# A change to a kernel

A Trainium2 kernel in Tile for eight cores. Each change is traced through the code before it is run; then its result is given, and at the end why.

## The inputs

From the reference program:

~~~python
D_MODEL = 1024
BATCH = 1
SEQ = 1024
DEPTH = 1
GRID_W = 64
CTX_LEN = 256
D_POOL = 1024
POOL_GROUPS = 4
POOL_WINDOWS = (2, 4, 8, 16)
POOL_GW = D_POOL // POOL_GROUPS
D_LRU = 1024
LRU_BLOCKS = 8
LRU_BW = D_LRU // LRU_BLOCKS
LRU_CONV_W = 4
LRU_C = 8.0
D_FF = 3 * D_MODEL
FFN_CONV_W = 3
N_MOD = 6
EPS = 1e-6
D_IN = D_POOL + 2 * D_LRU + 2 * D_MODEL
SPLITS = (D_POOL, D_POOL + D_LRU, D_POOL + 2 * D_LRU, D_POOL + 2 * D_LRU + D_MODEL)
kernel_name = 'hybrid_pool_rglru_convffn_dit_block'
_drawn_inputs = setup_float32
def setup_float32(seed: int = 0) -> dict:
    key = jax.random.key(0)
    ks = jax.random.split(key, 32)
    f32 = jnp.float32
    def nrm(k, shape, scale):
        return jax.random.normal(k, shape, f32) * scale
    p_lam = jax.random.uniform(ks[19], (DEPTH, 2, D_LRU), f32, 0.9, 0.999)
    return {
        'x': nrm(ks[0], (BATCH, SEQ, D_MODEL), 1.0),
        'c': nrm(ks[1], (BATCH, D_MODEL), 1.0),
        'ctx': nrm(ks[2], (BATCH, CTX_LEN, D_MODEL), 1.0),
        'c_ctx': nrm(ks[3], (D_MODEL,), 1.0),
        'w_mod': nrm(ks[4], (DEPTH, D_MODEL, N_MOD * D_MODEL), D_MODEL ** -0.5),
        'b_mod': nrm(ks[5], (DEPTH, N_MOD * D_MODEL), 0.01),
        'g_pre_mix': 1.0 + nrm(ks[6], (DEPTH, D_MODEL), 0.05),
        'g_post_mix': 1.0 + nrm(ks[7], (DEPTH, D_MODEL), 0.05),
        'g_pre_ffn': 1.0 + nrm(ks[8], (DEPTH, D_MODEL), 0.05),
        'g_post_ffn': 1.0 + nrm(ks[9], (DEPTH, D_MODEL), 0.05),
        'w_in': nrm(ks[10], (DEPTH, D_MODEL, D_IN), D_MODEL ** -0.5),
        'pool_w': nrm(ks[11], (DEPTH, POOL_GROUPS, POOL_GW, POOL_GW), POOL_GW ** -0.5),
        'pool_scale': 1.0 + nrm(ks[12], (DEPTH, D_POOL), 0.1),
        'lru_conv_w': nrm(ks[13], (DEPTH, LRU_CONV_W, D_LRU), LRU_CONV_W ** -0.5),
        'lru_conv_b': nrm(ks[14], (DEPTH, D_LRU), 0.01),
        'lru_wa': nrm(ks[15], (DEPTH, 2, LRU_BLOCKS, LRU_BW, LRU_BW), LRU_BW ** -0.5),
        'lru_ba': nrm(ks[16], (DEPTH, 2, D_LRU), 0.01),
        'lru_wx': nrm(ks[17], (DEPTH, 2, LRU_BLOCKS, LRU_BW, LRU_BW), LRU_BW ** -0.5),
        'lru_bx': nrm(ks[18], (DEPTH, 2, D_LRU), 0.01),
        'lru_lambda': jnp.log(p_lam) - jnp.log1p(-p_lam),
        'w_proj_pool': nrm(ks[20], (DEPTH, D_POOL, D_MODEL), D_POOL ** -0.5),
        'w_proj_lru': nrm(ks[21], (DEPTH, D_LRU, D_MODEL), D_LRU ** -0.5),
        'w_out': nrm(ks[22], (DEPTH, D_MODEL, D_MODEL), D_MODEL ** -0.5),
        'w_up': nrm(ks[23], (DEPTH, D_MODEL, 2 * D_FF), D_MODEL ** -0.5),
        'ffn_conv_w': nrm(ks[24], (DEPTH, FFN_CONV_W, FFN_CONV_W, 1, D_FF), 1.0 / FFN_CONV_W),
        'ffn_conv_b': nrm(ks[25], (DEPTH, D_FF), 0.01),
        'w_down': nrm(ks[26], (DEPTH, D_FF, D_MODEL), D_FF ** -0.5),
    }
def setup_float32(seed=0):
    import zlib
    import numpy as np
    out = dict(_drawn_inputs(seed))
    spreads = {}
    factors = {'ctx': 22.851,
     'b_mod': 3.164,
     'lru_conv_b': 6.088,
     'lru_ba': 64.0,
     'lru_bx': 39.628,
     'ffn_conv_b': 8.0}
    for name, (base, spread) in spreads.items():
        noise = np.random.default_rng([zlib.crc32(name.encode()), seed]).standard_normal(out[name].shape)
        drawn = base * np.exp(spread * noise) if base else spread * noise
        out[name] = __import__('jax').numpy.asarray(drawn.astype(out[name].dtype))
    for name, factor in factors.items():
        out[name] = (out[name] * factor).astype(out[name].dtype)
    return out
def setup_inputs():
    return {k: jnp.asarray(v).astype(jnp.bfloat16) for k, v in setup_float32(0).items()}
~~~

## The kernel

This version passes the check below. Parts that the changes do not touch are left out, as marked.

~~~python
import numpy as np
import ml_dtypes
import concourse.bass as bass
from concourse import mybir
from concourse.replica_groups import logical_to_physical_core_id, get_dma_mask_from_physical, CoreAddress
BF = mybir.dt.bfloat16
F32 = mybir.dt.float32
AF = mybir.ActivationFunctionType
OP = mybir.AluOpType
ET = mybir.EngineType
GROUPS = [list(range(8))]
ALL = ("core_a", "core_b", "hbm")
def input_shard_spec():
    return {
# ... lines 15 to 23 left out
        "ffn_conv_w": (None, None, None, None, ALL),
        "ffn_conv_b": (None, ALL),
    }
def pool_factors():
    facs = []
    for w in (2, 4, 8, 16):
# ... lines 30 to 38 left out
        rr = np.stack([r[:, 2 * t + p // 64].T for t in range(8)], axis=1)
        cc = c[:, p % 64].T
        facs.append(np.concatenate([rr.reshape(128, 128), cc], axis=1))
    return np.stack(facs).astype(np.float32)
class Arena:
    def __init__(self, pool):
        self.pool, self.taken = pool, []
    def __call__(self, name, shape, dtype, first, last):
        size = int(np.prod(shape[1:])) * (4 if dtype == F32 else 2)
        size = (size + 31) // 32 * 32
        at = 0
        live = sorted((o, o + s) for o, s, f, l in self.taken if not (l < first or f > last))
# ... lines 51 to 54 left out
        self.taken.append((at, size, first, last))
        return self.pool.tile(shape, dtype, name=name, offset=at)
    def top(self):
        return max(o + s for o, s, _, _ in self.taken)
def kernel(tc, ins, outs):
    nc = tc.nc
    out = outs[0]
    eye = np.eye(128)
    ident_d = nc.inline_tensor(np.stack([eye, -eye]).astype(ml_dtypes.bfloat16), name="ident_c")
# ... lines 64 to 70 stand in the diff
            uid[0] += 1
            n = banks * (512 if dtype == F32 else 1024)
            return pp.tile([128, n], dtype, name=f"ps{uid[0]}", offset=bank * 2048)
        def small(name, shape, dtype=F32):
            return sm.tile(shape, dtype, name=name)
        def after(inst, on):
            tc.add_manual_dep(inst.ins, on.ins.name, mybir.DependencyInfo(mybir.DependencyClass.Sync, mybir.DependencyReason.DATA),
                              reason="keep the DMA queues free for the exchange")
            return inst
        ccol = small("ccol", [128, 16], BF)
        xown = small("xown", [128, 1024], BF)
        cown = small("cown", [32, 1024], BF)
        ident2 = small("ident2", [128, 2, 128], BF)
        ident, nident = ident2[:, 0, :], ident2[:, 1, :]
        with nc.allow_non_contiguous_dma("two vectors of 1024 as columns"):
            nc.sync.dma_start(out=ccol[:, 0:8], in_=ins["c"][0].rearrange("(k p) -> p k", p=128))
            nc.sync.dma_start(out=ccol[:, 8:16], in_=ins["c_ctx"][:].rearrange("(k p) -> p k", p=128))
        nc.scalar.dma_start(out=cown[:], in_=ins["ctx"][0])
        nc.scalar.dma_start(out=xown[:], in_=ins["x"][0])
        pid = nc.sync.partition_id()
        wmod1 = A("wmod1", [128, 8, 256], BF, 0, 0)
        w_mod_v = ins["w_mod"][0].rearrange("(k p) c -> p k c", p=128)
        nc.sync.dma_start(out=wmod1[:], in_=w_mod_v[:, :, bass.ds(pid * 256, 256)])
# ... lines 94 to 96 left out
        rows = {}
        nrow = {0: 0, 1: 0}
        def vrow(eng, which, key, ap, n):
            at = nrow[which]
            rows[key] = (which, at)
            eng.dma_start(out=(st_a, st_b)[which][at:at + n, :], in_=ap)
            nrow[which] += n
        vrow(nc.sync, 0, "b_mod1", ins["b_mod"][0, bass.ds(pid * 256, 256)].rearrange("(k p) -> k p", p=128), 2)
        vrow(nc.gpsimd, 0, "g_pre_mix", ins["g_pre_mix"][0].rearrange("(k p) -> k p", p=128), 8)
        vrow(nc.gpsimd, 0, "lam", ins["lru_lambda"][0], 2)
        vrow(nc.gpsimd, 0, "conv_w", ins["lru_conv_w"][0], 4)
        vrow(nc.gpsimd, 0, "conv_b", ins["lru_conv_b"][:, :], 1)
        vrow(nc.gpsimd, 0, "ba", ins["lru_ba"][0], 2)
        vrow(nc.gpsimd, 0, "bx", ins["lru_bx"][0], 2)
        win = [A(f"win{b}", [128, 8, 128], BF, 0, 2) for b in range(3)]
        wing = A("wing", [128, 8, 256], BF, 0, 2)
        w_in_v = ins["w_in"][0].rearrange("(k p) c -> p k c", p=128)
        def load_win(b):
            return nc.sync.dma_start(out=win[b][:], in_=w_in_v[:, :, bass.ds(pid * 128 + b * 1024, 128)])
        fac = small("fac", [128, 192])
        nc.sync.dma_start(out=fac[:], in_=fac_d[bass.ds(pid // 2, 1), :, :].rearrange("g p f -> (g p) f"))
        load_win(1)
        wa = small("wa", [128, 2, 128], BF)
        wx = small("wx", [128, 2, 128], BF)
        nc.sync.dma_start(out=wa[:], in_=ins["lru_wa"][0].rearrange("s o c d -> c (s o) d"))
        nc.sync.dma_start(out=wx[:], in_=ins["lru_wx"][0].rearrange("s o c d -> c (s o) d"))
# ... lines 123 to 171 stand in the diff
                nc.tensor.matmul(pm[:, 2 * b:2 * b + 2], lhsT=wmod1[:, k, b * 128:(b + 1) * 128], rhs=csb[:, :, k],
                                 start=k == 0, stop=k == 7)
        modl1 = small("modl1", [128, 2, 2])
        nc.vector.tensor_tensor(modl1[:], pm[:, 0:4].rearrange("p (b j) -> p b j", j=2),
                                col("b_mod1", 0, 2).unsqueeze(2).to_broadcast([128, 2, 2]), OP.add)
        moda1 = small("moda1", [128, 8, 4])
        hA = [A(f"hA{i}", [128, 8, 2, 160], BF, 0, 2) for i in range(4)]
        upc = A("upc", [128, 259], BF, 1, 2)
        upx = A("upx", [128, 1027], BF, 1, 2)
        pmat = A("pmat", [128, 8, 16, 64], BF, 0, 1)
        def make_pmat(eng, t):
# ... lines 183 to 219 stand in the diff
            for q in range(n):
                d = nc.sync.dma_start(out=tile[:, q * step:(q + 1) * step], in_=src[:, q * step:(q + 1) * step])
                if len(chain) >= lag:
                    after(d, chain[-lag])
                chain.append(d)
        pw = A("pw", [128, 4, 2, 256], BF, 0, 3)
        paced(pw, ins["pool_w"][0].rearrange("g (i c) d -> c g i d", c=128), 1)
        wpp = A("wpp", [128, 8, 1024], BF, 0, 3)
# ... lines 228 to 286 stand in the diff
            if d == 0:
                parts = ((256, 0, 256), (512, 256, 512), (1024, 768, 512))
                view = p[:, 256:1536]
            else:
                parts = ((0, 256, 512), (512, 768, 512), (1024, 0, 256))
                view = p[:, 0:1280]
            for po, xo, n in parts:
                nc.tensor.matmul(p[:, po:po + n], lhsT=w[:, d, :], rhs=xc[:, xo:xo + n], start=True, stop=True)
            return view
        xcd = (xc[:, 0:1280], xc[:, 256:1536])
        a, T, a2, ti = [], [], [], []
        for d in range(2):
            a.append(A(f"a{d}", [128, 1280], F32, 1, 2))
# ... lines 300 to 380 stand in the diff
        nc.vector.tensor_tensor(send2[:], h[0][:, 256:1280], h[1][:, 0:1024], OP.add)
# ... lines 382 to 395 stand in the diff
                                 start=k == 0, stop=k == 7)
        modl2 = small("modl2", [128, 4])
        nc.vector.tensor_tensor(modl2[:], pm2[:, 0:4], col("b_mod2", 0, 4), OP.add)
        moda2 = small("moda2", [128, 8, 4])
        with tc.collective(replica_groups=GROUPS, shared_outs=[moda2[:]], sems=1) as cc:
            inc = cc.remote_dma_broadcast_einops(moda2[:], modl2[:], remote_sem=cc.sems[0], repeat="R p f -> S p R f")
# ... lines 402 to 433 stand in the diff
        def project(w, src, gate0, dst, bank):
            for half in range(2):
                p = P(bank + half)
                for j4 in range(4):
                    j = half * 4 + j4
                    for k in range(8):
                        nc.tensor.matmul(p[:, j4 * 128:(j4 + 1) * 128], lhsT=w[:, k, j * 128:(j + 1) * 128], rhs=src[:, k, :],
                                         start=k == 0, stop=k == 7)
# ... lines 442 to 453 stand in the diff
            r = small(f"r_{name}", [128, 1])
# ... lines 455 to 460 stand in the diff
            nc.vector.reciprocal(r[:], r[:])
            return r
        pmx = [P(6), P(7)]
        vg = A("vg", [128, 1024], F32, 3, 3)
# ... lines 465 to 473 stand in the diff
            nc.vector.scalar_tensor_tensor(x1[:, sl], vg[:, sl], r1[:], xown[:, sl], OP.mult, OP.add)
        r2 = part_rstd([x1[:, 0:512], x1[:, 512:1024]], 1.0 / 1024, "pre")
        nc.scalar.activation(dummy[:], eps[:], AF.Gelu_apprx_tanh)
        h2 = A("h2", [128, 1024], BF, 3, 3)
        h2T = [A(f"h2T{i}", [128, 2, 128], BF, 3, 4) for i in range(4)]
        h2A = [A(f"h2A{i}", [128, 8, 2, 128], BF, 3, 4) for i in range(4)]
        for half in range(2):
            sl = slice(half * 512, (half + 1) * 512)
            pt = P(2 + half, BF)
            nc.vector.tensor_scalar(h2[:, sl], x1[:, sl], r2[:], None, OP.mult)
            for k4 in range(4):
                k = half * 4 + k4
                nc.tensor.transpose(pt[:, k4 * 128:(k4 + 1) * 128], h2[:, k * 128:(k + 1) * 128], ident)
            for k4 in range(4):
                k = half * 4 + k4
                dst, src = h2T[k // 2][:, k % 2, :], pt[:, k4 * 128:(k4 + 1) * 128]
                if k % 2 == 0:
                    nc.vector.tensor_scalar(dst, src, sc_f[:, k:k + 1], sh2[:, k:k + 1], OP.mult, OP.add)
                else:
                    nc.scalar.activation(dst, src, AF.Identity, scale=sc_f[:, k:k + 1], bias=sh2[:, k:k + 1])
        with tc.collective(replica_groups=GROUPS, shared_outs=[t[:] for t in h2A], sems=4) as cc:
            for i in range(4):
# ... lines 496 to 505 stand in the diff
        for i in range(6):
            d = nc.sync.dma_start(out=wdn[i][:], in_=w_dn_v[:, i * 4:(i + 1) * 4, :])
            after(d, sent if i < 2 else chain[-2])
            chain.append(d)
        PE_TAPS, DVE_TAPS = (1, 4, 7), (0, 2, 3, 5, 6, 8)
        fdiag = small("fdiag", [128, 3, 3, 128], BF)
        for i, t in enumerate(PE_TAPS):
            for b in range(3):
                nc.gpsimd.tensor_scalar(fdiag[:, i, b, :], ident, col("fcw", t * 3 + b), 0.0, OP.mult, OP.add)
# ... lines 515 to 525 left out
        def up_mm(b, hh, bank):
            p = [P(bank), P(bank + 1)]
            for k in range(8):
                for half in range(2):
                    nc.tensor.matmul(p[half][:], lhsT=wup[:, k, hh, b * 128:(b + 1) * 128], rhs=h2x(k, half), start=k == 0, stop=k == 7)
            return p
        def evac_g(b, p):
            for half in range(2):
                nc.scalar.copy(gp[b][:, 1 + half * 8:9 + half * 8, 1:65], p[half][:].rearrange("p (r c) -> p r c", r=8))
        def evac_u(b, p):
            for half in range(2):
                nc.scalar.copy(us[b][:, half * 512:(half + 1) * 512], p[half][:])
        def tap(b, t, lo=0, n=16):
            return gp[b][:, lo + t // 3:lo + t // 3 + n, t % 3:t % 3 + 64]
        def conv_pe(b, bank):
            p = [P(bank), P(bank + 1)]
            for half in range(2):
                for i, t in enumerate(PE_TAPS):
                    nc.tensor.matmul(p[half][:], lhsT=fdiag[:, i, b, :], rhs=tap(b, t, half * 8, 8), start=i == 0, stop=i == 2)
            return p
        def conv_dve(b, p):
            c = cv[b % 2]
            c3 = c[:].rearrange("p (r c) -> p r c", r=16)
            for i, t in enumerate(DVE_TAPS):
                w = col("fcw", t * 3 + b)
                if i == 0:
                    for half in range(2):
                        nc.vector.scalar_tensor_tensor(c3[:, half * 8:half * 8 + 8], tap(b, t, half * 8, 8), w,
                                                       p[half][:].rearrange("p (r c) -> p r c", r=8), OP.mult, OP.add)
                else:
                    nc.vector.scalar_tensor_tensor(c3, tap(b, t), w, c3, OP.mult, OP.add)
            for half in range(2):
                sl = slice(half * 512, (half + 1) * 512)
                nc.scalar.activation(ge[b][:, sl], c[:, sl], AF.Gelu_apprx_tanh, bias=col("fcb", b))
# ... lines 560 to 562 left out
        g0 = [P(0), P(1)]
        g1 = [P(2), P(3)]
        for k in range(8):
            for b, acc in ((0, g0), (1, g1)):
                for half in range(2):
                    nc.tensor.matmul(acc[half][:], lhsT=wup[:, k, 0, b * 128:(b + 1) * 128], rhs=h2x(k, half), start=k == 0, stop=k == 7)
# ... lines 569 to 586 left out
        nc.scalar.activation(dummy[:], eps[:], AF.Sqrt)
        glu(2)
        pf = [P(4 + q) for q in range(4)]
        order = [(b, r, q) for b in range(2) for r in range(8) for q in range(4)] + [(2, r, q) for q in range(4) for r in range(8)]
        seen = [0] * 4
        for b, r, q in order:
            kt = r * 3 + b
            nc.tensor.matmul(pf[q][:, :256], lhsT=gur[b][:, r, :], rhs=wdn[kt // 4][:, kt % 4, q * 256:(q + 1) * 256],
                             start=seen[q] == 0, stop=seen[q] == 23)
# ... lines 596 to 605 stand in the diff
        with tc.collective(replica_groups=GROUPS, shared_outs=[yall[:]], sems=4) as cc:
            for arm in tc.SwitchCoreId([ET.Pool], n=128):
                rank = arm.logical % 8
                here = [logical_to_physical_core_id(arm.logical - rank + j, 0) for j in range(8)]
                masks = [get_dma_mask_from_physical(s, here[0]) for s in here]
                dst = CoreAddress.from_physical(here[0])
                for q in range(4):
                    cc.remote_dma(yall[:, q, rank, :], yb[:, q, :], remote_sem=cc.sems[q], pid=dst.pnc, routing_id=dst.rid,
                                  dma_engine_mask=masks[rank])
                if rank == 0:
                    for q in range(4):
                        cc.wait_inc(cc.sems[q], sum(bin(m).count("1") for m in masks), acquire=[yall[:, q]])
# ... lines 618 to 620 left out
~~~

## The check

Each version is built for the chip and then run in the instruction-level simulator with its race detector on. The run must end, and the outputs must be finite and agree with the reference within bounds. A version can fail by a data race, a semaphore race, a deadlock, NaN or inf, wrong values, a read of memory that it has not written, or a refusal by the build. The simulator fills memory that was never written with NaN and refuses most reads of bytes that still belong to an earlier tile. Tile gives a tile its slot at its first write; tiles of one tag take their slots in the order in which the code first writes them, while other ready work may be reordered; a deadlock over slots is found when the kernel is built. The race detector takes semaphore waits and drains, with what follows from them, as order. Queue order serves between TensorE's matmuls and transposes, except in the row-tile case below; on another engine it does not order a compute instruction's write after an earlier compute instruction's read, whatever the distance. It also counts as data races, when nothing orders them, two engines on one PSUM bank and 32-partition quadrant, reads included; two matmuls from different row tiles of one tiling mode into one bank and quadrant; and two Pool instructions in which different Q7 cores both read or both write the same 16 partitions, the cores being counted from each operand's start partition. A wait on an engine's compute instruction covers its earlier compute instructions. Most reads of SBUF or PSUM bytes last written under another tensor's name are refused, padding included.

## Change 1, to the kernel above

~~~diff
--- before.py
+++ after.py
@@ -64,7 +64,7 @@
     fac_d = nc.inline_tensor(pool_factors(), name="poolfac_c")
     with tc.sbuf_pool(name="small", bufs=1) as sm, tc.sbuf_pool(name="arena", bufs=1) as big, \
             tc.psum_pool(name="psum", bufs=1) as pp, \
-            tc.manual_schedule(engines={ET.SP, ET.Activation, ET.Pool}):
+            tc.manual_schedule():
         A = Arena(big)
         uid = [0]
         def P(bank, dtype=F32, banks=1):
@@ -123,49 +123,50 @@
         eps = small("eps", [128, 1])
         nc.vector.memset(eps[:], 1e-6)
         dummy = small("dummy", [128, 1])
-        nc.scalar.activation(dummy[:], eps[:], AF.Tanh)
-        cth = small("cth", [128, 16])
-        nc.scalar.activation(cth[:], ccol[:], AF.Tanh, scale=0.5)
         nc.scalar.activation(dummy[:], eps[:], AF.Sqrt)
-        csil = small("csil", [128, 16])
-        nc.vector.scalar_tensor_tensor(csil[:], cth[:], 1.0, ccol[:], OP.add, OP.mult)
-        csb = small("csb", [128, 2, 8], BF)
-        nc.vector.tensor_scalar(csb[:].rearrange("p a k -> p (a k)"), csil[:], 0.5, None, OP.mult)
+        vca = small("vca", [128, 21])
+        vcb = small("vcb", [128, 66])
+        def col(key, i=0, n=1):
+            which, o = rows[key]
+            return (vca, vcb)[which][:, o + i:o + i + n]
         ssq = small("ssq", [128, 2])
-        nc.vector.memset(ssq[:], 1.0)
         junk = small("junk", [128, 1024], BF)
         junka = small("junka", [128, 1024], BF)
-        nc.scalar.activation(junka[0:32, :], cown[:], AF.Square, accum_out=ssq[0:32, 1:2])
-        nc.vector.scalar_tensor_tensor(junk[:], xown[:], 1.0, xown[:], OP.mult, OP.mult, accum_out=ssq[:, 0:1])
         rstd = small("rstd", [128, 2])
-        nc.scalar.activation(rstd[:], ssq[:], AF.Sqrt, scale=1.0 / 1024, bias=eps[:])
-        nc.vector.reciprocal(rstd[:], rstd[:])
         xs = A("xs", [128, 1024], BF, 0, 0)
         cs_ = A("cs_", [32, 1024], BF, 0, 0)
         sendh = [A(f"sendh{i}", [128, 4, 160], BF, 0, 2) for i in range(2)]
+        nc.scalar.activation(junka[0:32, :], cown[:], AF.Square, accum_out=ssq[0:32, 1:2])
+        nc.vector.scalar_tensor_tensor(junk[:], xown[:], 1.0, xown[:], OP.mult, OP.mult, accum_out=ssq[:, 0:1])
+        nc.scalar.activation(rstd[:, 0:1], ssq[:, 0:1], AF.Sqrt, scale=1.0 / 1024, bias=eps[:])
+        nc.scalar.activation(rstd[0:32, 1:2], ssq[0:32, 1:2], AF.Sqrt, scale=1.0 / 1024, bias=eps[0:32, :])
+        nc.vector.reciprocal(rstd[:, 0:1], rstd[:, 0:1])
         for i in range(2):
             sl = slice(i * 512, (i + 1) * 512)
             nc.vector.tensor_scalar(xs[:, sl], xown[:, sl], rstd[:, 0:1], None, OP.mult)
-            nc.vector.tensor_scalar(cs_[:, sl], cown[:, sl], rstd[0:32, 1:2], None, OP.mult)
+        nc.vector.reciprocal(rstd[0:32, 1:2], rstd[0:32, 1:2])
+        nc.vector.tensor_scalar(cs_[:], cown[:], rstd[0:32, 1:2], None, OP.mult)
+        cth = small("cth", [128, 16])
+        nc.scalar.activation(cth[:], ccol[:], AF.Tanh, scale=0.5)
+        csil = small("csil", [128, 16])
+        csb = small("csb", [128, 2, 8], BF)
+        ptv = []
         for i in range(2):
             pt = P(3 + i, BF)
-            ptv = pt[:, 0:640].rearrange("p (k t) -> p k t", k=4)
+            ptv.append(pt[:, 0:640].rearrange("p (k t) -> p k t", k=4))
             for k in range(4):
                 kk = i * 4 + k
-                nc.tensor.transpose(ptv[:, k, 0:128], xs[:, kk * 128:(kk + 1) * 128], ident)
-                nc.tensor.transpose(ptv[:, k, 128:160], cs_[:, kk * 128:(kk + 1) * 128], ident[0:32, 0:32])
-            if i == 0:
-                nc.vector.tensor_copy(sendh[i][:], ptv)
-            else:
-                sent = nc.scalar.copy(sendh[i][:], ptv)
-        vca = small("vca", [128, 21])
-        vcb = small("vcb", [128, 66])
+                nc.tensor.transpose(ptv[i][:, k, 0:128], xs[:, kk * 128:(kk + 1) * 128], ident)
+            for k in range(4):
+                kk = i * 4 + k
+                nc.tensor.transpose(ptv[i][:, k, 128:160], cs_[:, kk * 128:(kk + 1) * 128], ident[0:32, 0:32])
+        nc.vector.tensor_copy(sendh[0][:], ptv[0])
+        sent = nc.scalar.copy(sendh[1][:], ptv[1])
+        nc.vector.scalar_tensor_tensor(csil[:], cth[:], 1.0, ccol[:], OP.add, OP.mult)
+        nc.vector.tensor_scalar(csb[:].rearrange("p a k -> p (a k)"), csil[:], 0.5, None, OP.mult)
         pva = P(1, BF)
         nc.tensor.transpose(pva[:, 0:21], st_a[:], ident[0:21, 0:21])
         nc.vector.tensor_copy(vca[:], pva[:, 0:21])
-        def col(key, i=0, n=1):
-            which, o = rows[key]
-            return (vca, vcb)[which][:, o + i:o + i + n]
         pm = P(2)
         for b in range(2):
             for k in range(8):
@@ -183,37 +184,70 @@
             eng.tensor_tensor(pmat[:, t], fac[:, 128:192].unsqueeze(1).to_broadcast([128, 16, 64]),
                               fac[:, t * 16:(t + 1) * 16].unsqueeze(2).to_broadcast([128, 16, 64]), OP.mult)
         with tc.collective(replica_groups=GROUPS, shared_outs=[moda1[:]] + [h[:] for h in hA], sems=5) as cc:
-            incs = [cc.remote_dma_broadcast_einops(moda1[:], modl1[:].rearrange("p b j -> p (b j)"), remote_sem=cc.sems[4], repeat="R p f -> S p R f")]
-            for i in range(4):
-                incs.append(cc.remote_dma_broadcast_einops(hA[i][:].rearrange("p r k t -> p r (k t)"),
-                                                           sendh[i // 2][:, (i % 2) * 2:(i % 2) * 2 + 2, :].rearrange("p k t -> p (k t)"),
-                                                           remote_sem=cc.sems[i], repeat="R p f -> S p R f"))
-            cc.wait_inc(cc.sems[4], incs[0], acquire=[moda1[:]])
+            def send_h(i):
+                return cc.remote_dma_broadcast_einops(hA[i][:].rearrange("p r k t -> p r (k t)"),
+                                                      sendh[i // 2][:, (i % 2) * 2:(i % 2) * 2 + 2, :].rearrange("p k t -> p (k t)"),
+                                                      remote_sem=cc.sems[i], repeat="R p f -> S p R f")
+            inc = send_h(0)
+            inc_m = cc.remote_dma_broadcast_einops(moda1[:], modl1[:].rearrange("p b j -> p (b j)"), remote_sem=cc.sems[4], repeat="R p f -> S p R f")
+            for i in range(1, 4):
+                send_h(i)
+            make_pmat(nc.gpsimd, 6)
+            make_pmat(nc.gpsimd, 7)
+            cc.wait_inc(cc.sems[4], inc_m, acquire=[moda1[:]])
             nc.gpsimd.memset(upc[:, 0:2], 0.0)
             nc.gpsimd.memset(upc[:, 258:259], 0.0)
             nc.gpsimd.memset(upx[:, 0:2], 0.0)
             nc.gpsimd.memset(upx[:, 1026:1027], 0.0)
-            cc.wait_inc(cc.sems[0], incs[1], acquire=[hA[0][:]])
-            make_pmat(nc.gpsimd, 7)
-            for i in range(1, 4):
-                cc.wait_inc(cc.sems[i], incs[1 + i], acquire=[hA[i][:]])
+            for i in range(4):
+                cc.wait_inc(cc.sems[i], inc, acquire=[hA[i][:]])
         mod1 = moda1[:].rearrange("p r (b j) -> p (r b) j", j=2)
+        lam = col("lam", 0, 2)
+        nlam = small("nlam", [128, 2])
+        nc.vector.tensor_scalar(nlam[:], lam, -1.0, None, OP.mult)
+        alam = small("alam", [128, 2])
+        nc.vector.tensor_tensor(alam[:], lam, nlam[:], OP.max)
+        elam = small("elam", [128, 2])
+        nc.scalar.activation(elam[:], alam[:], AF.Exp, scale=-1.0)
+        llam = small("llam", [128, 2])
+        nc.scalar.activation(llam[:], elam[:], AF.Ln, bias=1.0)
+        nc.scalar.activation(dummy[:], eps[:], AF.Tanh)
+        hba = small("hba", [128, 4])
+        nc.vector.tensor_scalar(hba[:], col("ba", 0, 4), 0.5, None, OP.mult)
+        cdiag = small("cdiag", [128, 4, 128], BF)
+        for k in range(4):
+            nc.vector.tensor_scalar(cdiag[:, k, :], ident, col("conv_w", k), None, OP.mult)
+        for t in range(3):
+            make_pmat(nc.vector, t)
+        spl = small("spl", [128, 2])
+        nc.vector.scalar_tensor_tensor(spl[:], nlam[:], 0.0, llam[:], OP.max, OP.add)
+        cs = small("cs", [128, 2])
+        nc.vector.tensor_scalar(cs[:], spl[:], -4.0, None, OP.mult)
+        ncs = small("ncs", [128, 2])
+        nc.vector.tensor_scalar(ncs[:], spl[:], 4.0, None, OP.mult)
         sc_x = small("sc_x", [128, 8])
         sc_c = small("sc_c", [128, 8])
         nc.vector.scalar_tensor_tensor(sc_x[:], mod1[:, 8:16, 0], 1.0, col("g_pre_mix", 0, 8), OP.add, OP.mult)
         nc.vector.scalar_tensor_tensor(sc_c[:], mod1[:, 8:16, 1], 1.0, col("g_pre_mix", 0, 8), OP.add, OP.mult)
         shb = small("shb", [128, 8, 2], BF)
         nc.vector.tensor_copy(shb[:], mod1[:, 0:8, :])
+        def bc(v):
+            return v.unsqueeze(2).to_broadcast([128, 8, 128])
+        w1x = A("w1x", [128, 8, 128], BF, 0, 2)
+        w1c = A("w1c", [128, 8, 128], BF, 0, 2)
+        nc.vector.tensor_tensor(w1x[:], win[1][:], bc(sc_x[:]), OP.mult)
+        nc.vector.tensor_tensor(w1c[:], win[1][:], bc(sc_c[:]), OP.mult)
+        pb = P(2)
+        for k in range(8):
+            nc.tensor.matmul(pb[:, 0:2], lhsT=win[1][:, k, :], rhs=shb[:, k, :], start=k == 0, stop=k == 7)
+        b1 = small("b1", [128, 2])
+        nc.vector.tensor_copy(b1[:], pb[:, 0:2])
+        for t in range(3, 5):
+            make_pmat(nc.vector, t)
         after(load_win(0), sent)
         nc.sync.dma_start(out=wing[:], in_=w_in_v[:, :, bass.ds(pid * 256 + 3072, 256)])
         load_win(2)
         vrow(nc.sync, 1, "b_mod2", ins["b_mod"][0, bass.ds(pid * 512 + 2048, 512)].rearrange("(k p) -> k p", p=128), 4)
-        vrow(nc.gpsimd, 1, "pool_scale", ins["pool_scale"][0].rearrange("(k p) -> k p", p=128), 8)
-        vrow(nc.gpsimd, 1, "g_post_mix", ins["g_post_mix"][0].rearrange("(k p) -> k p", p=128), 8)
-        vrow(nc.gpsimd, 1, "g_pre_ffn", ins["g_pre_ffn"][0].rearrange("(k p) -> k p", p=128), 8)
-        vrow(nc.gpsimd, 1, "g_post_ffn", ins["g_post_ffn"][0].rearrange("(k p) -> k p", p=128), 8)
-        vrow(nc.gpsimd, 1, "fcw", ins["ffn_conv_w"][0].rearrange("a b o (k p) -> (a b o k) p", p=128), 27)
-        vrow(nc.gpsimd, 1, "fcb", ins["ffn_conv_b"][0].rearrange("(k p) -> k p", p=128), 3)
         chain = []
         def paced(tile, src, n, lag=3):
             step = tile.shape[1] // n
@@ -228,59 +262,31 @@
         wpl = A("wpl", [128, 8, 1024], BF, 0, 3)
         for w, key in ((wpp, "w_proj_pool"), (wpl, "w_proj_lru")):
             paced(w, ins[key][0].rearrange("(k p) c -> p k c", p=128), 4)
-        lam = col("lam", 0, 2)
-        nlam = small("nlam", [128, 2])
-        nc.vector.tensor_scalar(nlam[:], lam, -1.0, None, OP.mult)
-        alam = small("alam", [128, 2])
-        nc.vector.tensor_tensor(alam[:], lam, nlam[:], OP.max)
-        elam = small("elam", [128, 2])
-        nc.scalar.activation(elam[:], alam[:], AF.Exp, scale=-1.0)
-        llam = small("llam", [128, 2])
-        nc.scalar.activation(llam[:], elam[:], AF.Ln, bias=1.0)
-        nc.scalar.activation(dummy[:], eps[:], AF.Tanh)
-        spl = small("spl", [128, 2])
-        nc.vector.scalar_tensor_tensor(spl[:], nlam[:], 0.0, llam[:], OP.max, OP.add)
-        cs = small("cs", [128, 2])
-        nc.vector.tensor_scalar(cs[:], spl[:], -4.0, None, OP.mult)
-        ncs = small("ncs", [128, 2])
-        nc.vector.tensor_scalar(ncs[:], spl[:], 4.0, None, OP.mult)
-        hba = small("hba", [128, 4])
-        nc.vector.tensor_scalar(hba[:], col("ba", 0, 4), 0.5, None, OP.mult)
-        cdiag = small("cdiag", [128, 4, 128], BF)
-        for k in range(4):
-            nc.vector.tensor_scalar(cdiag[:, k, :], ident, col("conv_w", k), None, OP.mult)
-        def bc(v):
-            return v.unsqueeze(2).to_broadcast([128, 8, 128])
-        w1x = A("w1x", [128, 8, 128], BF, 0, 2)
-        w1c = A("w1c", [128, 8, 128], BF, 0, 2)
-        nc.vector.tensor_tensor(w1x[:], win[1][:], bc(sc_x[:]), OP.mult)
-        nc.vector.tensor_tensor(w1c[:], win[1][:], bc(sc_c[:]), OP.mult)
-        pb = P(2)
-        for k in range(8):
-            nc.tensor.matmul(pb[:, 0:2], lhsT=win[1][:, k, :], rhs=shb[:, k, :], start=k == 0, stop=k == 7)
-        b1 = small("b1", [128, 2])
-        nc.vector.tensor_copy(b1[:], pb[:, 0:2])
+        wmod2 = A("wmod2", [128, 8, 512], BF, 2, 3)
+        paced(wmod2, w_mod_v[:, :, bass.ds(pid * 512 + 2048, 512)], 2)
+        wout = A("wout", [128, 8, 1024], BF, 2, 3)
+        w_out_v = ins["w_out"][0].rearrange("(k p) c -> p k c", p=128)
+        paced(wout[:, 0:4], w_out_v[:, 0:4], 2)
         def hx(k, half):
             return hA[k // 2][:, half * 4:half * 4 + 4, k % 2, 0:128]
         pu = [P(5), P(6), P(7)]
         for k in range(8):
+            for half in range(2):
+                nc.tensor.matmul(pu[1 + half][:], lhsT=w1x[:, k, :], rhs=hx(k, half), start=k == 0, stop=k == 7)
             nc.tensor.matmul(pu[0][:, :256], lhsT=w1c[:, k, :], rhs=hA[k // 2][:, :, k % 2, 128:160], start=k == 0, stop=k == 7)
-            for half in range(2):
-                nc.tensor.matmul(pu[1 + half][:], lhsT=w1x[:, k, :], rhs=hx(k, half), start=k == 0, stop=k == 7)
         nc.scalar.activation(upx[:, 2:514], pu[1][:], AF.Identity, bias=b1[:, 0:1])
+        nc.vector.tensor_scalar(upx[:, 514:1026], pu[2][:], b1[:, 0:1], None, OP.add)
         nc.vector.tensor_scalar(upc[:, 2:258], pu[0][:, :256], b1[:, 1:2], None, OP.add)
-        nc.vector.tensor_scalar(upx[:, 514:1026], pu[2][:], b1[:, 0:1], None, OP.add)
         xc = A("xc", [128, 1536], BF, 1, 2)
-        pcv = P(0, banks=3)
-        for k in range(4):
-            nc.tensor.matmul(pcv[:, 512:1024], lhsT=cdiag[:, k, :], rhs=upx[:, k:k + 512], start=k == 0, stop=k == 3)
-        nc.vector.tensor_scalar(xc[:, 256:768], pcv[:, 512:1024], col("conv_b"), None, OP.add)
-        for k in range(4):
-            nc.tensor.matmul(pcv[:, 256:512], lhsT=cdiag[:, k, :], rhs=upc[:, k:k + 256], start=k == 0, stop=k == 3)
-        nc.vector.tensor_scalar(xc[:, 0:256], pcv[:, 256:512], col("conv_b"), None, OP.add)
-        for k in range(4):
-            nc.tensor.matmul(pcv[:, 1024:1536], lhsT=cdiag[:, k, :], rhs=upx[:, 512 + k:1024 + k], start=k == 0, stop=k == 3)
-        nc.scalar.activation(xc[:, 768:1280], pcv[:, 1024:1536], AF.Identity, bias=col("conv_b"))
+        pcv = [P(0), P(1), P(2)]
+        for p, o, n, src in ((pcv[2], 768, 512, lambda k: upx[:, 512 + k:1024 + k]), (pcv[1], 256, 512, lambda k: upx[:, k:k + 512]),
+                             (pcv[0], 0, 256, lambda k: upc[:, k:k + 256])):
+            for k in range(4):
+                nc.tensor.matmul(p[:, :n], lhsT=cdiag[:, k, :], rhs=src(k), start=k == 0, stop=k == 3)
+            if o == 256:
+                nc.scalar.activation(xc[:, o:o + n], p[:, :n], AF.Identity, bias=col("conv_b"))
+            else:
+                nc.vector.tensor_scalar(xc[:, o:o + n], p[:, :n], col("conv_b"), None, OP.add)
         nc.gpsimd.tensor_copy(xc[:, 1280:1536], xc[:, 0:256])
         def gate(w, d, bank):
             p = P(bank, banks=3)
@@ -300,81 +306,83 @@
             T.append(A(f"T{d}", [128, 1280], BF, 1, 2))
             a2.append(A(f"a2{d}", [128, 1280], BF, 1, 2))
             ti.append(A(f"ti{d}", [128, 1280], BF, 1, 2))
-        tr = [A("tr", [128, 1280], F32, 1, 2)] * 2
-        def rgate(d, bank):
-            nc.scalar.activation(tr[d][:], gate(wa, d, bank), AF.Tanh, scale=0.5, bias=hba[:, d:d + 1])
+        tr = [A(f"tr{d}", [128, 1280], F32, 1, 2) for d in range(2)]
+        for d in range(2):
+            nc.scalar.activation(tr[d][:], gate(wa, d, 3 - 3 * d), AF.Tanh, scale=0.5, bias=hba[:, d:d + 1])
             nc.scalar.activation(a[d][:], tr[d][:], AF.Exp, scale=cs[:, d:d + 1], bias=cs[:, d:d + 1])
+        for d in range(2):
             nc.scalar.activation(T[d][:], tr[d][:], AF.Tanh, scale=ncs[:, d:d + 1], bias=ncs[:, d:d + 1])
-            nc.gpsimd.tensor_tensor(a2[d][:], a[d][:], a[d][:], OP.mult)
-            nc.vector.scalar_tensor_tensor(a2[d][:], a2[d][:], 1.0, T[d][:], OP.add, OP.mult)
-        def igate(d, bank):
-            nc.scalar.activation(ti[d][:], gate(wx, d, bank), AF.Tanh, scale=0.5, bias=hba[:, 2 + d:3 + d])
-            nc.vector.tensor_scalar(ti[d][:], ti[d][:], 1.0, None, OP.add)
-            nc.vector.tensor_tensor(ti[d][:], ti[d][:], xcd[d], OP.mult)
-        rgate(0, 3)
-        igate(0, 0)
-        rgate(1, 3)
-        igate(1, 0)
-        for d in range(2):
-            nc.scalar.activation(T[d][:], a2[d][:], AF.Sqrt, scale=0.25)
-        nc.scalar.activation(dummy[:], eps[:], AF.Gelu_apprx_tanh)
-        h = T
-        nc.vector.tensor_tensor(ti[0][:], ti[0][:], T[0][:], OP.mult)
-        nc.vector.tensor_tensor_scan(h[0][:], a[0][:], ti[0][:], 0.0, OP.mult, OP.add)
-        nc.vector.tensor_tensor(ti[1][:], ti[1][:], T[1][:], OP.mult)
-        nc.vector.tensor_tensor_scan(h[1][:, ::-1], a[1][:, ::-1], ti[1][:, ::-1], 0.0, OP.mult, OP.add)
-        for t in range(7):
-            make_pmat(nc.vector, t)
-        w0x = win[0]
-        nc.vector.tensor_tensor(w0x[:], win[0][:], bc(sc_x[:]), OP.mult)
+        pb2 = P(6)
+        for b in range(3):
+            for k in range(8):
+                lhsT = wing[:, k, b * 128:(b + 1) * 128] if b < 2 else win[2][:, k, :]
+                nc.tensor.matmul(pb2[:, b:b + 1], lhsT=lhsT, rhs=shb[:, k, 0:1], start=k == 0, stop=k == 7)
+        nc.vector.tensor_tensor(win[0][:], win[0][:], bc(sc_x[:]), OP.mult)
+        bg = small("bg", [128, 3])
+        nc.vector.tensor_scalar(bg[:, 0:2], pb2[:, 0:2], 0.5, None, OP.mult)
+        nc.vector.tensor_copy(bg[:, 2:3], pb2[:, 2:3])
+        nc.gpsimd.tensor_tensor(wing[:, :, 128:256], wing[:, :, 128:256], bc(sc_x[:]), OP.mult)
+        make_pmat(nc.vector, 5)
+        nc.vector.tensor_tensor(win[2][:], win[2][:], bc(sc_x[:]), OP.mult)
         up = A("up", [128, 8, 128], BF, 1, 1)
         for half in range(2):
-            p = P(6 + half)
+            p = P(7 - half)
             for t in range(4):
                 tt = half * 4 + t
                 for k in range(8):
                     nc.tensor.matmul(p[:, t * 128:(t + 1) * 128], lhsT=hA[k // 2][:, tt, k % 2, 0:128],
-                                     rhs=w0x[:, k, :], start=k == 0, stop=k == 7)
+                                     rhs=win[0][:, k, :], start=k == 0, stop=k == 7)
             nc.vector.tensor_copy(up[:, half * 4:(half + 1) * 4, :].rearrange("p t c -> p (t c)"), p[:])
+            nc.scalar.activation(ti[half][:], gate(wx, half, 3 - 3 * half), AF.Tanh, scale=0.5, bias=hba[:, 2 + half:3 + half])
+        for d in range(2):
+            nc.gpsimd.tensor_tensor(a2[d][:], a[d][:], a[d][:], OP.mult)
+        nc.vector.tensor_tensor(wing[:, :, 0:128], wing[:, :, 0:128], bc(sc_x[:]), OP.mult)
+        nc.vector.scalar_tensor_tensor(a2[0][:], a2[0][:], 1.0, T[0][:], OP.add, OP.mult)
         send0 = A("send0", [128, 8, 128], BF, 1, 2)
         for half in range(2):
-            p = P(6 + half)
+            p = P(7 - half)
             for t in range(8):
                 nc.tensor.matmul(p[:], lhsT=up[:, t, :], rhs=pmat[:, t, half * 8:half * 8 + 8, :], start=t == 0, stop=False)
             for t in range(4):
                 nc.tensor.matmul(p[:, t * 128:(t + 1) * 128], lhsT=up[:, half * 4 + t, :], rhs=nident, start=False, stop=t == 3)
             nc.vector.tensor_copy(send0[:, half * 4:(half + 1) * 4, :], p[:].rearrange("p (s t) -> p s t", s=4))
+            if half == 0:
+                nc.vector.tensor_scalar(ti[0][:], ti[0][:], 1.0, None, OP.add)
+                nc.vector.scalar_tensor_tensor(a2[1][:], a2[1][:], 1.0, T[1][:], OP.add, OP.mult)
+        nc.vector.tensor_tensor(ti[0][:], ti[0][:], xcd[0], OP.mult)
+        for d in range(2):
+            nc.scalar.activation(T[d][:], a2[d][:], AF.Sqrt, scale=0.25)
+        nc.scalar.activation(dummy[:], eps[:], AF.Gelu_apprx_tanh)
+        nc.vector.tensor_scalar(ti[1][:], ti[1][:], 1.0, None, OP.add)
+        nc.vector.tensor_tensor(ti[1][:], ti[1][:], xcd[1], OP.mult)
         recv0 = A("recv0", [128, 8, 128], BF, 1, 3)
         def a2a(dst, src, f):
             with tc.collective(replica_groups=GROUPS, shared_outs=[dst[:]], sems=1) as cc:
                 inc = cc.remote_dma_broadcast_einops(dst[:].rearrange(f), src, remote_sem=cc.sems[0], rearrange="R p S f -> S p R f")
                 cc.wait_inc(cc.sems[0], inc, acquire=[dst[:]])
         a2a(recv0, send0[:], "p r t -> p r t")
-        wgx, w2x = wing, win[2]
-        pb2 = P(5)
-        for b in range(3):
-            for k in range(8):
-                lhsT = wing[:, k, b * 128:(b + 1) * 128] if b < 2 else win[2][:, k, :]
-                nc.tensor.matmul(pb2[:, b:b + 1], lhsT=lhsT, rhs=shb[:, k, 0:1], start=k == 0, stop=k == 7)
-        for b in range(2):
-            nc.vector.tensor_tensor(wgx[:, :, b * 128:(b + 1) * 128], wing[:, :, b * 128:(b + 1) * 128], bc(sc_x[:]), OP.mult)
-        nc.vector.tensor_tensor(w2x[:], win[2][:], bc(sc_x[:]), OP.mult)
-        bg = small("bg", [128, 3])
-        nc.vector.tensor_scalar(bg[:, 0:2], pb2[:, 0:2], 0.5, None, OP.mult)
-        nc.vector.tensor_copy(bg[:, 2:3], pb2[:, 2:3])
+        h = T
+        nc.vector.tensor_tensor(ti[0][:], ti[0][:], T[0][:], OP.mult)
+        nc.vector.tensor_tensor_scan(h[0][:], a[0][:], ti[0][:], 0.0, OP.mult, OP.add)
+        nc.vector.tensor_tensor(ti[1][:], ti[1][:], T[1][:], OP.mult)
+        nc.vector.tensor_tensor_scan(h[1][:, ::-1], a[1][:, ::-1], ti[1][:, ::-1], 0.0, OP.mult, OP.add)
         send1 = A("send1", [128, 8, 2, 128], BF, 1, 2)
         gl = A("gl", [128, 1024], BF, 1, 2)
-        for b in (2, 0, 1):
-            for half in range(2):
-                p = P(6 + half)
+        for b, bank in ((2, 3), (0, 0), (1, 6)):
+            for half in range(2):
+                p = P(bank + half)
                 for k in range(8):
-                    lhsT = wgx[:, k, b * 128:(b + 1) * 128] if b < 2 else w2x[:, k, :]
+                    lhsT = wing[:, k, b * 128:(b + 1) * 128] if b < 2 else win[2][:, k, :]
                     nc.tensor.matmul(p[:], lhsT=lhsT, rhs=hx(k, half), start=k == 0, stop=k == 7)
                 if b == 2:
                     nc.scalar.activation(gl[:, half * 512:(half + 1) * 512], p[:], AF.Gelu_apprx_tanh, bias=bg[:, 2:3])
                 else:
                     nc.scalar.activation(send1[:, half * 4:(half + 1) * 4, b, :], p[:].rearrange("p (s t) -> p s t", s=4), AF.Tanh,
                                          scale=0.5, bias=bg[:, b:b + 1])
+        for key, n in (("pool_scale", 8), ("g_post_mix", 8), ("g_pre_ffn", 8), ("g_post_ffn", 8)):
+            vrow(nc.gpsimd, 1, key, ins[key][0].rearrange("(k p) -> k p", p=128), n)
+        vrow(nc.gpsimd, 1, "fcw", ins["ffn_conv_w"][0].rearrange("a b o (k p) -> (a b o k) p", p=128), 27)
+        vrow(nc.gpsimd, 1, "fcb", ins["ffn_conv_b"][0].rearrange("(k p) -> k p", p=128), 3)
         recv1 = A("recv1", [128, 8, 2, 128], BF, 1, 3)
         a2a(recv1, send1[:].rearrange("p s b t -> p s (b t)"), "p r b t -> p r (b t)")
         send2 = A("send2", [128, 1024], BF, 1, 2)
@@ -382,14 +390,16 @@
         sent = nc.vector.tensor_tensor(send2[:], send2[:], gl[:], OP.mult)
         recv2 = A("recv2", [128, 8, 128], BF, 1, 3)
         a2a(recv2, send2[:].rearrange("p (s t) -> p s t", s=8), "p r t -> p r t")
-        wout = A("wout", [128, 8, 1024], BF, 2, 3)
-        wmod2 = A("wmod2", [128, 8, 512], BF, 2, 3)
-        after(nc.sync.dma_start(out=wmod2[:], in_=w_mod_v[:, :, bass.ds(pid * 512 + 2048, 512)]), sent)
-        paced(wout, ins["w_out"][0].rearrange("(k p) c -> p k c", p=128), 4)
+        for q in range(2):
+            after(nc.sync.dma_start(out=wout[:, 4 + q * 2:6 + q * 2], in_=w_out_v[:, 4 + q * 2:6 + q * 2]), sent)
+        wup = A("wup", [128, 8, 2, 384], BF, 3, 4)
+        w_up_v = ins["w_up"][0].rearrange("(k p) c -> p k c", p=128)
+        for hh in range(2):
+            nc.sync.dma_start(out=wup[:, :, hh, :], in_=w_up_v[:, :, bass.ds(pid * 384 + hh * 3072, 384)])
         pvb = P(5, BF)
         nc.tensor.transpose(pvb[:, 0:66], st_b[:], ident[0:66, 0:66])
         nc.vector.tensor_copy(vcb[:], pvb[:, 0:66])
-        pm2 = P(5)
+        pm2 = P(2)
         for b in range(4):
             for k in range(8):
                 nc.tensor.matmul(pm2[:, b:b + 1], lhsT=wmod2[:, k, b * 128:(b + 1) * 128], rhs=csb[:, 0, k:k + 1],
@@ -402,32 +412,17 @@
             cc.wait_inc(cc.sems[0], inc, acquire=[moda2[:]])
         mod2 = moda2[:].rearrange("p r b -> p (r b)")
         ga1, sh2, sc2, ga2 = (mod2[:, i * 8:(i + 1) * 8] for i in range(4))
-        sc_f = small("sc_f", [128, 8])
-        gp1 = small("gp1", [128, 8], BF)
-        gp2 = small("gp2", [128, 8], BF)
-        nc.vector.scalar_tensor_tensor(sc_f[:], sc2, 1.0, col("g_pre_ffn", 0, 8), OP.add, OP.mult)
-        nc.vector.scalar_tensor_tensor(gp1[:], ga1, 0.5, col("g_post_mix", 0, 8), OP.mult, OP.mult)
-        nc.vector.tensor_tensor(gp2[:], ga2, col("g_post_ffn", 0, 8), OP.mult)
-        grow = []
-        for gi, g in enumerate((gp1, gp2)):
-            gr = small(f"grow{gi}", [128, 1024], BF)
-            for half in range(2):
-                p = P(4 + half)
-                for k in range(4):
-                    kk = half * 4 + k
-                    nc.tensor.matmul(p[:, k * 128:(k + 1) * 128], lhsT=g[:, kk:kk + 1].to_broadcast([128, 128]), rhs=ident, start=True, stop=True)
-                nc.scalar.copy(gr[:, half * 512:(half + 1) * 512], p[:])
-            grow.append(gr)
         ypT = A("ypT", [128, 8, 128], BF, 3, 3)
         for half in range(2):
-            p = P(half)
+            p = P(5 - half)
             for j4 in range(4):
                 j = half * 4 + j4
                 for i in range(2):
                     nc.tensor.matmul(p[:, j4 * 128:(j4 + 1) * 128], lhsT=pw[:, j // 2, i, (j % 2) * 128:(j % 2 + 1) * 128],
                                      rhs=recv0[:, 2 * (j // 2) + i, :], start=i == 0, stop=i == 1)
-            nc.vector.tensor_tensor(ypT[:, half * 4:half * 4 + 4, :], p[:].rearrange("p (j t) -> p j t", j=4),
-                                    col("pool_scale", half * 4, 4).unsqueeze(2).to_broadcast([128, 4, 128]), OP.mult)
+            for j4 in range(4):
+                j = half * 4 + j4
+                nc.scalar.activation(ypT[:, j, :], p[:, j4 * 128:(j4 + 1) * 128], AF.Copy, scale=col("pool_scale", j))
         m1 = [A(f"m1{h}", [128, 4, 128], BF, 3, 3) for h in range(2)]
         m2 = [A(f"m2{h}", [128, 4, 128], BF, 3, 3) for h in range(2)]
         mT = [A(f"mT{h}", [128, 4, 128], BF, 3, 3) for h in range(2)]
@@ -442,12 +437,27 @@
                 r = gate0 + half * 2
                 nc.vector.scalar_tensor_tensor(dst[half][:], recv1[:, r:r + 2, :, :].rearrange("p r b t -> p (r b) t"), 1.0,
                                                p[:].rearrange("p (j t) -> p j t", j=4), OP.add, OP.mult)
+                if dst is m2:
+                    nc.vector.tensor_tensor(mT[half][:], m1[half][:], m2[half][:], OP.add)
         project(wpp, ypT, 0, m1, 2)
         project(wpl, recv2, 4, m2, 0)
-        for half in range(2):
-            nc.vector.tensor_tensor(mT[half][:], m1[half][:], m2[half][:], OP.add)
         nc.scalar.activation(dummy[:], eps[:], AF.Sqrt)
-        def part_rstd(parts, scale, name):
+        sc_f = small("sc_f", [128, 8])
+        gp1 = small("gp1", [128, 8], BF)
+        gp2 = small("gp2", [128, 8], BF)
+        nc.vector.scalar_tensor_tensor(gp1[:], ga1, 0.5, col("g_post_mix", 0, 8), OP.mult, OP.mult)
+        nc.vector.tensor_tensor(gp2[:], ga2, col("g_post_ffn", 0, 8), OP.mult)
+        nc.vector.scalar_tensor_tensor(sc_f[:], sc2, 1.0, col("g_pre_ffn", 0, 8), OP.add, OP.mult)
+        grow = [small(f"grow{gi}", [128, 1024], BF) for gi in range(2)]
+        def gain_row(gi, bank):
+            for half in range(2):
+                p = P(bank + half)
+                for k in range(4):
+                    kk = half * 4 + k
+                    nc.tensor.matmul(p[:, k * 128:(k + 1) * 128], lhsT=(gp1, gp2)[gi][:, kk:kk + 1].to_broadcast([128, 128]), rhs=ident, start=True, stop=True)
+                nc.scalar.copy(grow[gi][:, half * 512:(half + 1) * 512], p[:])
+        gain_row(0, 2)
+        def part_rstd(parts, scale, name, beside=None):
             n = len(parts)
             sq = small(f"sq_{name}", [128, n])
             bs = small(f"bs_{name}", [128, n])
@@ -455,6 +465,8 @@
             for i, part in enumerate(parts):
                 w = part.shape[-1]
                 nc.scalar.activation(junka[:, i * w:(i + 1) * w], part, AF.Square, accum_out=sq[:, i:i + 1])
+                if beside:
+                    beside(i)
                 if i < n - 1:
                     nc.vector.scalar_tensor_tensor(bs[:, i:i + 1], sq[:, i:i + 1], scale, eps[:] if i == 0 else bs[:, i - 1:i], OP.mult, OP.add)
             nc.scalar.activation(r[:], sq[:, n - 1:n], AF.Sqrt, scale=scale, bias=bs[:, n - 2:n - 1])
@@ -465,9 +477,9 @@
         for half in range(2):
             for k in range(8):
                 nc.tensor.matmul(pmx[half][:], lhsT=mT[k // 4][:, k % 4, :], rhs=wout[:, k, half * 512:(half + 1) * 512], start=k == 0, stop=k == 7)
-            sl = slice(half * 512, (half + 1) * 512)
-            nc.vector.tensor_tensor(vg[:, sl], pmx[half][:], grow[0][:, sl], OP.mult)
-        r1 = part_rstd([p[:] for p in pmx], 1.0 / 4096, "mix")
+        gain_row(1, 4)
+        r1 = part_rstd([p[:] for p in pmx], 1.0 / 4096, "mix",
+                       lambda i: nc.vector.tensor_tensor(vg[:, i * 512:i * 512 + 512], pmx[i][:], grow[0][:, i * 512:i * 512 + 512], OP.mult))
         x1 = A("x1", [128, 1024], F32, 3, 5)
         for half in range(2):
             sl = slice(half * 512, (half + 1) * 512)
@@ -496,10 +508,6 @@
                 inc = cc.remote_dma_broadcast_einops(h2A[i][:].rearrange("p r k t -> p r (k t)"), h2T[i][:].rearrange("p k t -> p (k t)"),
                                                      remote_sem=cc.sems[i], repeat="R p f -> S p R f")
                 cc.wait_inc(cc.sems[i], inc, acquire=[h2A[i][:]])
-        wup = A("wup", [128, 8, 2, 384], BF, 3, 4)
-        w_up_v = ins["w_up"][0].rearrange("(k p) c -> p k c", p=128)
-        for hh in range(2):
-            nc.sync.dma_start(out=wup[:, :, hh, :], in_=w_up_v[:, :, bass.ds(pid * 384 + hh * 3072, 384)])
         sent = nc.scalar.copy(dummy[:], h2T[3][:, 1, 0:1])
         wdn = [A(f"wdn{i}", [128, 4, 1024], BF, 3, 5) for i in range(6)]
         w_dn_v = ins["w_down"][0].rearrange("(k p) c -> p k c", p=128)
@@ -596,10 +604,8 @@
             seen[q] += 1
         vg2 = A("vg2", [128, 1024], F32, 5, 5)
         yb = A("yb", [128, 4, 256], BF, 5, 5)
-        for q in range(4):
-            sl = slice(q * 256, (q + 1) * 256)
-            nc.vector.tensor_tensor(vg2[:, sl], pf[q][:, :256], grow[1][:, sl], OP.mult)
-        r3 = part_rstd([p[:, :256] for p in pf], 1.0 / 1024, "ffn")
+        r3 = part_rstd([p[:, :256] for p in pf], 1.0 / 1024, "ffn",
+                       lambda i: nc.vector.tensor_tensor(vg2[:, i * 256:i * 256 + 256], pf[i][:, :256], grow[1][:, i * 256:i * 256 + 256], OP.mult))
         for q in range(4):
             sl = slice(q * 256, (q + 1) * 256)
             nc.vector.scalar_tensor_tensor(yb[:, q, :], vg2[:, sl], r3[:], x1[:, sl], OP.mult, OP.add)
~~~

### Trace

**Step 1. Hunks in order.**
- `manual_schedule()` loses its engine set, so the restriction to SP, Activation and Pool goes.
- Front end: the `ssq` memset is removed, `rstd` is computed by column, transposes are regrouped (banks 3, 4), and `vca`, `vcb` and `col` move up.
- First exchange: `send_h(0)` goes before `moda1`, one `inc` serves `sems[0..3]`, and `make_pmat` 6 and 7 run on Pool.
- The lambda, `cdiag`, `w1x` and `b1` blocks move up; the `nc.gpsimd` `vrow` loads of `st_b` move after `send1`.
- `wmod2` and half of `wout` (phases 2 to 3) load early.
- Convolution takes banks 0, 1, 2. Gates keep banks 3 to 5 and 0 to 2, and `tr` becomes two tiles.
- `pb2` goes to bank 6; `up` and `send0` use 7 then 6; gate projections use 3/4, 0/1, 6/7.
- `wup` loads earlier, `pm2` moves to bank 2, `ypT` goes through ScalarE, `gain_row` is split, and `part_rstd` gains `beside`.

**Step 2. `ssq` without its memset.** Is column 1, partitions 32 to 127, ever read? The readers are `ssq[:, 0:1]` and `ssq[0:32, 1:2]`. The accumulators write exactly those ranges. `rstd` is read as `[:, 0:1]` and `[0:32, 1:2]`, with `eps[0:32, :]` matching. No unwritten byte is read.

**Step 3. Front-end transposes.** Each `ptv[i]` is 4 × 160 bf16 = 1280 bytes in one bank. For k=0 the columns are 0 to 127 and 128 to 159; k=3 ends at 640. Every column is written before the two copies, DVE on bank 3 and ScalarE on bank 4. Nothing accumulates there. `csb` is written before the `pm` matmuls.

**Step 4. One `inc` for four semaphores.** Do `sems[1..3]` receive what `sems[0]` does? All four calls go through `send_h` with a `[128, 320]` source and the same `repeat`, so the counts are equal. `moda1` keeps `inc_m` on `sems[4]`. Pool issues all five sends before its first wait, and every core runs the same order. No core waits for a send standing behind a wait.

**Step 5. Arena addresses.** Lines 51 to 54 are left out; a lowest-gap fit is assumed, with lines 94 to 96 adding nothing. In bytes:
- `wmod1` 0–4096, `win` 4096–10240, `wing` to 14336, `xs` and `cs_` to 18432, `sendh` to 20992, `hA` to 41472.
- `pmat` (0,1) 41472–57856, `w1x` and `w1c` to 61952, `pw` to 66048, `wpp` to 82432, `wpl` to 98816.
- `wmod2` (2,3), 8192 bytes: `pmat` does not count as live, so it lands at 41472–49664, over `pmat`.
- `wout` (2,3), 16384 bytes: only 8192 remain there, so it lands at 98816–115200.
- `xc` 14336–17408; `a0` through `tr1` 115200–151040.
- `up` (1,1), 2048 bytes: gaps 2624–4096 and 17408–18432 are too small, and `wout` does not count, so it lands at 98816, over `wout`.

So two loads stand in the code before the last use of bytes they share. Does this corrupt or deadlock?

**Step 6. Following the overlap.** A tile gets its place at its first write. `pmat` is first written by `make_pmat(nc.gpsimd, 6)`, before all these loads in the code. The `wmod2` load must therefore wait until `pmat` is released, after the last `send0` matmul that reads it. What stands behind it on SP? Its second piece, both early `wout` pieces, then the rest of `wout`, `wup`, the `wdn` loads and the output stores.

Do the instructions leading to that release need anything behind `wmod2`? They need `up`, `win[0]`, `wing`, `win[2]`, `shb`, `hA`, `wa`, `wx` and `make_pmat(5)`. The weights are loaded by SP earlier: `after(load_win(0), sent)`, `wing`, `load_win(2)` all precede `paced(wmod2, ...)`. PE, DVE, ScalarE and Pool can continue while SP waits.

**Step 7. `up` against `wout`.** If `wout` were placed first, `up` would wait for the `pmx` matmuls, which depend on `recv0`, hence on `up`: a cycle. But `wout` follows `wmod2` on SP, `wmod2` follows release of `pmat`, and that release needs `up` already written and read. So `up` takes its bytes first. Could `wmod2` be placed before `pmat`? Its load waits through `after(d, chain[-lag])` behind `pw` and pieces of `wpp` and `wpl`, while Pool reaches `pmat` right after its five sends. The remaining risk is a builder that walks all engines in one list and cannot pass the blocked load; no printed line shows that.

**Step 8. Space.** In phase 3, `wup` is at 0–12288, `h2A` ends at 40960 with two pieces at 49664–57856, and four `wdn` fit in 115200–147968. Two more follow `recv2` at 169472, ending at 185856. Visible small tiles add about 20256 bytes, giving 206112 against about 212800. That leaves over 6 KiB, and the hidden phase 4 tiles can use the retired `pw`, `wpp`, `wpl` and `wout` area.

**Step 9. PSUM in code order.** `pb` on bank 2 is read by `b1` before `pcv[2]`. `pu[0]` on bank 5 is read before `gate(wa, 0, 3)`. `pb2` on bank 6 is read by `bg` before the second `up` half writes P(6). `gate(wx, 0, 3)` is read before the P(3) and P(4) projections, and `gate(wx, 1, 0)` before P(0), P(1) and `pm2`. `gain_row(1, 4)` follows the `ypT` reads. Each of these old tiles ends before its successor's first write.

**Step 10. Weights scaled in place.** `pb2` needs unscaled `wing` and `win[2]`; its matmuls precede the scaling. Pool writes `wing` columns 128 to 255, DVE 0 to 127. Pool's operands are all in SBUF. `win[0]` is not part of `pb2`.

**Step 11. Arithmetic of the scan.** `T` is made from `tr[d]` after `a[d]`; `a2` becomes `(a²+1)·T`, then a square root with 0.25. `ti[0]` and `ti[1]` each get +1, `xcd[d]` and `T[d]` once. The convolution ranges 768–1280, 256–768 and 0–256, with the copy to 1280–1536, fill `xc`.

**Step 12. Later reads.** `st_b` rows are 4 + 32 + 27 + 3 = 66, all loaded before the `pvb` transpose, with `b_mod2` still first. `ypT` uses a `[128, 1]` scale with `AF.Copy`; the Trainium skill's ScalarE page allows a per-partition scale. `wout` pieces 0:2, 2:4, 4:6, 6:8 cover all eight. `wup` lies over `win`, `wing`, `upc` and `upx`, whose readers are earlier and do not need SP.

**Step 13. `beside`.** ScalarE squares `pmx[i]` while DVE multiplies the same bank. The Trainium skill's PSUM page counts two readers as a collision. They access the same tile, and the dependency tracker serialises two engines on one bank of a tensor. `vg`, `vg2` and both `grow` rows exist by then.

**Step 14. Weighing.** No certain fault was found. The riskiest new access is the early `wmod2` load over `pmat`, with `wout` over `up` behind it. SP order, with `wmod2` paced before `wout`, and the weights loaded earlier close it. The forecast is a pass, with a build-time slot deadlock as the main alternative.

Verdict before the run: it passes the check (chance of passing: 68 in 100).

### Result

The version deadlocked.

~~~text
concourse.bass_interp.DeadlockException: Deadlock detected!
Tile wmod2_300 (needed by I-301, InstDMACopy from kernel.py::255) is waiting for a slot of tag 'offset=41472 bytes=8192 bufs=1 align_bytes=32' of pool 'arena' (bufs=1); live tiles on the bytes of that tag's free slots: pmat_216.
If tiles on the same bytes must be live at the same time, give one of them other bytes, for example with offset= or a larger ring window.
Core 0, ins I-302, InstDMACopy from kernel.py::255 deadlocked waiting for instruction I-301, InstDMACopy from kernel.py::255 to start in instruction I-302
Core 0, ins I-304, InstDMACopy from kernel.py::255 deadlocked waiting for instruction I-302, InstDMACopy from kernel.py::255 to start in instruction I-304
Core 0, ins I-446, InstTensorCopy from kernel.py::335 deadlocked waiting for instruction I-304, InstDMACopy from kernel.py::255 to start in instruction I-446
Core 0, ins I-485, InstTensorCopy from kernel.py::335 deadlocked waiting for instruction I-446, InstTensorCopy from kernel.py::335 to start in instruction I-485
Core 0, ins I-493, InstTensorTensor from kernel.py::339 deadlocked waiting for instruction I-485, InstTensorCopy from kernel.py::335 to start in instruction I-493
Core 0, ins I-494, InstTensorScalarPtr from kernel.py::340 deadlocked waiting for instruction I-493, InstTensorTensor from kernel.py::339 to start in instruction I-494
Core 0, ins I-497, InstMatmult from kernel.py::345 deadlocked waiting for instruction I-446, InstTensorCopy from kernel.py::335 to complete in instruction I-497
Core 0, ins I-498, InstMatmult from kernel.py::345 deadlocked waiting for instruction I-446, InstTensorCopy from /op
~~~

## Trying a fix

The message, cut at its end, says that `wmod2_300` at 41472 waits for live `pmat_216`. The `paced` DMAs I-302 and I-304 queue behind its load I-301, and the `up` copy I-446 waits for I-304. I-304 is a `wout` load: the change writes `wout` early but declares it `2, 3`. By the arena arithmetic of step 5, `up`, declared `1, 1`, therefore shares offset 98816 with it. Step 7 named this cycle but dismissed it. Tile keeps overlapping first writes in program order, so `up` needs `wout` loaded and finished with, `wout` queues behind `wmod2`, and `wmod2` needs the `pmat` readers, which need `up`. A repair must separate `wout` from `up`. Declaring `wout` live from phase 1 does so and keeps every load early. `wmod2` over `pmat` alone is no cycle.

~~~diff
--- before.py
+++ after.py
@@ -265,5 +265,5 @@
         wmod2 = A("wmod2", [128, 8, 512], BF, 2, 3)
         paced(wmod2, w_mod_v[:, :, bass.ds(pid * 512 + 2048, 512)], 2)
-        wout = A("wout", [128, 8, 1024], BF, 2, 3)
+        wout = A("wout", [128, 8, 1024], BF, 1, 3)
         w_out_v = ins["w_out"][0].rearrange("(k p) c -> p k c", p=128)
         paced(wout[:, 0:4], w_out_v[:, 0:4], 2)
~~~

By step 5's arithmetic `wout` stays at 98816 and `up` moves to 151040, so the `pmat` readers no longer need SP. Later tiles move up 2048 bytes: the last `wdn` ends at 187904, and with 20256 bytes of small tiles the total is 208160 against about 212800. Four `wdn` still fit below `recv0`. The left-out allocations and a race that the deadlock hid remain the risks, but a pass is more likely. Chance of passing: 80 in 100.

The patched version passed the check.

The pass confirms that taking `wout` off the bytes of `up` cures the fault; the patched version was not run on a chip. It gives up no load's place, but the last tiles end 2048 bytes higher by step 5's fit, which assumes lines 51 to 54. "the `pmat` readers no longer need SP" is too wide: they still need `win` and `wing`, loaded ahead of `wmod2`. `wmod2` is still declared from phase 2 and waits for `pmat`, and the `wout` pieces queue behind it on SP, so "keeps every load early" is true of the code order only. "A repair must separate `wout` from `up`" is too strict as well: loading `wout` after the last use of `up` in the code would also break the cycle.

## Why change 1 failed

The rule that decides is settled from the tools' source: of tiles placed by offset that overlap, Tile keeps the first writes in code order, and each waits for the last use of the tiles written earlier on its bytes. The first kernel was protected because it created and loaded `wout` and `wmod2` after `send2`, behind every use of `up` and `pmat` in the code.

On a chip. The build stops while the instructions are being ordered, so no program exists and nothing reaches a chip.

The trace in hindsight. Step 7 went wrong. It dismissed the cycle with "So `up` takes its bytes first", which lets a write that stands later in the code overtake a blocked load. The printed order, `paced(wout[:, 0:4], w_out_v[:, 0:4], 2)` above `nc.vector.tensor_copy(up[...`, together with step 5's own 98816 for both tiles, gave the opposite. The argument used the stall itself as protection.

Step 6's "PE, DVE, ScalarE and Pool can continue while SP waits" falls with it, since the copy into `up` is held. Its narrower claim, that the `wmod2` load must wait for `pmat`, holds; the patched version passed with that wait in place.

Step 7's remaining risk, a builder that walks all engines in one list, was not needed: the order of first writes is enough. Step 14's claim that SP order and the weights loaded earlier "close it" is false for the same reason as step 7. Step 12's claim that the readers under `wup` "do not need SP" is false too: the gate projections that read `wing` stand behind the copy into `up`, which waits for the `wout` load on SP.

Step 4 treats `wait_inc` as a Pool wait; by default it executes nothing, so its point about sends behind waits was not needed. The 41472 of step 5 agrees with the message.

To carry over. When a load is moved earlier into a tile whose arena bytes overlap other tiles by phase, list every tile on those bytes and compare code order of first writes with the declared phases. Then check whether the older tile's release depends on anything that must itself wait for the moved load or for a load queued behind it, such as the first write of a later tile on the bytes of one of those loads.
